# A change to a kernel

A Trainium2 kernel in raw Bass. Each change is traced through the code before it is run; then its result is given, and at the end why.

## The inputs

From the reference program:

~~~python
D_MODEL = 1024
BATCH = 1
SEQ = 512
DEPTH = 1
CHUNK = 64
RWKV_HEADS = 16
RWKV_HEAD_DIM = 64
RWKV_DIM = RWKV_HEADS * RWKV_HEAD_DIM
DECAY_LORA = 64
ICL_LORA = 64
GATE_LORA = 128
RWKV_COLS = 3 * RWKV_DIM + DECAY_LORA + ICL_LORA + GATE_LORA
RWKV_SPLITS = (RWKV_DIM, 2 * RWKV_DIM, 3 * RWKV_DIM, 3 * RWKV_DIM + DECAY_LORA, 3 * RWKV_DIM + DECAY_LORA + ICL_LORA)
GN_EPS = 64e-5
ATT_HQ = 16
ATT_HKV = 4
ATT_GROUP = ATT_HQ // ATT_HKV
ATT_DH = 64
WINDOW = 128
WINDOW_CHUNKS = WINDOW // CHUNK
Q_COLS = ATT_HQ * ATT_DH
KV_COLS = ATT_HKV * ATT_DH
QKV_COLS = Q_COLS + 2 * KV_COLS
N_BRANCH = 2
GATE_COLS = N_BRANCH * D_MODEL
IN_COLS = RWKV_COLS + QKV_COLS + GATE_COLS
D_FF = 2816
CONV_WIDTH = 3
RMS_EPS = 1e-6
NEG_INF = -1e30
kernel_name = 'hybrid_rwkv7_swa_sink_convffn'
_drawn_inputs = setup_inputs
def setup_inputs(seed: int = 0) -> dict:
    key = jax.random.key(seed)
    ks = jax.random.split(key, 32)
    f32 = jnp.float32
    L = DEPTH
    def nrm(k, shape, scale):
        return jax.random.normal(k, shape, f32) * scale
    return {
        'x': nrm(ks[0], (BATCH, SEQ, D_MODEL), 1.0),
        'norm1_g': 1.0 + nrm(ks[1], (L, D_MODEL), 0.05),
        'w_in': nrm(ks[2], (L, D_MODEL, IN_COLS), D_MODEL ** -0.5),
        'rwkv_mu': jax.random.uniform(ks[3], (L, RWKV_COLS), f32),
        'w0': jax.random.uniform(ks[4], (L, RWKV_DIM), f32, -6.0, 0.0),
        'w2': nrm(ks[5], (L, DECAY_LORA, RWKV_DIM), 0.1),
        'a0': nrm(ks[6], (L, RWKV_DIM), 0.5),
        'a2': nrm(ks[7], (L, ICL_LORA, RWKV_DIM), ICL_LORA ** -0.5),
        'g2': nrm(ks[8], (L, GATE_LORA, RWKV_DIM), GATE_LORA ** -0.5),
        'k_k': 0.85 + nrm(ks[9], (L, RWKV_DIM), 0.05),
        'k_a': 1.0 + nrm(ks[10], (L, RWKV_DIM), 0.05),
        'r_k': nrm(ks[11], (L, RWKV_HEADS, RWKV_HEAD_DIM), 0.1),
        'lnx_w': 1.0 + nrm(ks[12], (L, RWKV_DIM), 0.05),
        'lnx_b': nrm(ks[13], (L, RWKV_DIM), 0.02),
        'b_qkv': nrm(ks[14], (L, QKV_COLS), 0.02),
        'attn_sink': nrm(ks[15], (L, ATT_HQ), 1.0),
        'gate_b': nrm(ks[16], (L, GATE_COLS), 0.1),
        'w_proj_a': nrm(ks[17], (L, RWKV_DIM, D_MODEL), RWKV_DIM ** -0.5),
        'w_proj_b': nrm(ks[18], (L, Q_COLS, D_MODEL), Q_COLS ** -0.5),
        'w_out': nrm(ks[19], (L, D_MODEL, D_MODEL), D_MODEL ** -0.5),
        'norm2_g': 1.0 + nrm(ks[20], (L, D_MODEL), 0.05),
        'w_up': nrm(ks[21], (L, D_MODEL, 2 * D_FF), D_MODEL ** -0.5),
        'conv_w': nrm(ks[22], (L, CONV_WIDTH, 2 * D_FF), CONV_WIDTH ** -0.5),
        'conv_b': nrm(ks[23], (L, 2 * D_FF), 0.02),
        'w_down': nrm(ks[24], (L, D_FF, D_MODEL), D_FF ** -0.5),
        'normf_g': 1.0 + nrm(ks[25], (D_MODEL,), 0.05),
    }
def setup_inputs(seed=0):
    import zlib
    import numpy as np
    out = dict(_drawn_inputs(seed))
    spreads = {}
    factors = {'w2': 4.484,
     'k_k': 4.216,
     'k_a': 3.26,
     'lnx_w': 3.757,
     'lnx_b': 8.0,
     'b_qkv': 4.393,
     'attn_sink': 8.0,
     'gate_b': 4.425,
     'conv_b': 4.033}
    for name, (base, spread) in spreads.items():
        noise = np.random.default_rng([zlib.crc32(name.encode()), seed]).standard_normal(out[name].shape)
        drawn = base * np.exp(spread * noise) if base else spread * noise
        out[name] = __import__('jax').numpy.asarray(drawn.astype(out[name].dtype))
    for name, factor in factors.items():
        out[name] = (out[name] * factor).astype(out[name].dtype)
    return out
~~~

## The kernel

This version passes the check below. Parts that the changes do not touch are left out, as marked.

~~~python
from contextlib import ExitStack, contextmanager
import numpy as np
import concourse.bass as bass
from concourse import mybir
F32 = mybir.dt.float32
F32R = mybir.dt.float32r
F16 = mybir.dt.float16
U32 = mybir.dt.uint32
ALU = mybir.AluOpType
ACT = mybir.ActivationFunctionType
AX = mybir.AxisListType.X
P = 128
T = 512
D = 1024
KT = D // P
NT = T // P
C = 128
HD = 64
PAIRS = 8
DFF = 2816
FT = DFF // P
RW = 3328
QKV = 1536
AC = 64
# ... lines 25 to 28 left out
RAW, HL = 4, 2
N_AUX, N_QKV, N_RKV, N_GATE, N_PROJ, N_OUT, N_UP = 0, 2, 14, 38, 54, 70, 78
N_DOWN = N_UP + 2 * FT
N_END = N_DOWN + 3 * KT
DOWN_K = (8, 8, FT - 16)
PARAMS, N_PAR = {}, 0
# ... lines 35 to 37 left out
    PARAMS[_name] = (N_PAR, _n)
    N_PAR += _n
PAR_ROWS = (126, 88, 88)
class Chain:
    def __init__(self, eng, sem):
        self.eng, self.sem, self.base, self.k = eng, sem, 0, 0
    def __call__(self, ins):
        self.k += 1
        ins.then_inc(self.sem, 1)
# ... lines 47 to 55 left out
def build(nc, x, norm1_g, w_in, rwkv_mu, w0, w2, a0, a2, g2, k_k, k_a, r_k, lnx_w, lnx_b,
          b_qkv, attn_sink, gate_b, w_proj_a, w_proj_b, w_out, norm2_g, w_up, conv_w,
          conv_b, w_down, normf_g, out):
    with ExitStack() as ctx:
        def sb(name, shape, dt=F32):
            return ctx.enter_context(nc.sbuf_tensor(name, shape, dt))
        def sem(name):
            return ctx.enter_context(nc.semaphore(name))
        ident = sb("ident", [P, P])
# ... lines 65 to 78 left out
        eps_col = sb("eps_col", [P, 2])
        sink = sb("sink", [P, 8])
        lora = sb("lora", [P, D])
        g2s = sb("g2s", [P, D])
        lora_w_in = sb("lora_w_in", [P, T])
        lora_a_in = sb("lora_a_in", [P, T])
        lora_g_in = sb("lora_g_in", [P, T])
        raw = sb("raw", [P, RAW, KT, P])
        whi = sb("whi", [P, HL, KT, P], F32R)
# ... lines 88 to 93 stand in the diff
        K = 1024
        def size(shape, dt):
            return (int(np.prod(shape[1:])) * (2 if dt == F16 else 4) + 31) // 32 * 32
        def at(off, name, shape, dt=F32):
            assert off + size(shape, dt) <= arena_bytes, name
            return nc.alloc_sbuf_tensor_at(name, shape, dt, offset=base + off)
        def taker(off, end):
            place = [off]
            def take(name, shape, dt=F32):
                t = at(place[0], name, shape, dt)
                place[0] += size(shape, dt)
                assert place[0] <= end, name
                return t
            return take
        XHL, ZR, QR, KVR = 0, 32 * K, 80 * K, 96 * K
# ... lines 109 to 117 left out
        rows = at(QR + 4 * K, "rows", [P, 3, P])
        mixed = at(WR, "mixed", [P, 2, T])
        gst = at(WR + 4 * K, "gst", [P, 2, T])
        take = taker(WR + 8 * K, arena_bytes)
# ... lines 122 to 131 left out
        take = taker(KVR, arena_bytes)
# ... lines 133 to 145 left out
        take = taker(XHL, ZR)
# ... lines 147 to 159 left out
        up = take("up", [P, 4, HD])
        zp = take("zp", [P, 4, HD])
        state = take("state", [P, P])
        stm = take("stm", [P, P])
        lorap = take("lorap", [P, P])
# ... lines 165 to 171 stand in the diff
        yal = at(XHL + 16 * K, "yal", [P, KT, T], F32R)
        ybh = at(ZR + 16 * K, "ybh", [P, KT, T], F32R)
        ybl = at(ZR + 32 * K, "ybl", [P, KT, T], F32R)
        mh = at(ZR, "mh", [P, KT, T], F32R)
        ml = at(QR, "ml", [P, KT, T], F32R)
        gl = at(KVR, "gl", [P, 2, 2, T])
        gs = at(KVR + 28 * K + 8 * K, "gs", [P, 2, 2, T])
        ta = at(KVR + 8 * K, "ta", [P, 2, T])
        xblk = at(KVR + 12 * K, "xblk", [P, 2, NT, P])
        hh = at(ZR, "hh", [P, FT, T], F32R)
        hl = at(ZR + 2 * K * FT, "hl", [P, FT, T], F32R)
        X1 = ZR + 4 * K * FT
# ... lines 184 to 195 stand in the diff
        w_hi = sem("w_hi")
        w_lo = sem("w_lo")
        slot_done = sem("slot_done")
        ps_free = sem("ps_free")
# ... lines 200 to 204 left out
        rows_in = sem("rows_in")
# ... lines 206 to 232 left out
        pair_done = sem("pair_done")
# ... lines 234 to 284 left out
        yh_ready = sem("yh_ready")
        yl_ready = sem("yl_ready")
# ... lines 287 to 298 left out
        silu_ready = sem("silu_ready")
        h_ready = sem("h_ready")
        hh_ready = sem("hh_ready")
# ... lines 302 to 310 stand in the diff
        w_down_v = w_down[0].rearrange("(k p) c -> p k c", p=P)
        w_out_v = w_out[0].rearrange("(k p) c -> p k c", p=P)
        w_pa_v = w_proj_a[0].rearrange("(k p) c -> p k c", p=P)
        w_pb_v = w_proj_b[0].rearrange("(h k p) c -> h p k c", h=2, p=HD)
        w_q_v = w_in[0, :, RW:RW + D].rearrange("(k p) (h t c) -> h p k t c", p=P, h=2, c=HD)
        w_k_v = w_in[0, :, RW + D:RW + QKV].rearrange("(k p) (b h t c) -> b h p k t c", p=P, b=2,
                                                      h=2, c=HD)
        x_v = x[0].rearrange("(j p) c -> p j c", p=P)
        out_v = out[0].rearrange("(j p) c -> p j c", p=P)
        def flat(ap):
            return ap.rearrange("p a b -> p (a b)")
# ... lines 322 to 325 left out
        def _(sp):
            def load(n, b, pieces, reuse=True):
                if reuse:
                    sp.wait_ge(w_lo, n - 3)
                for dst, src in pieces:
                    sp.dma_start(dst, src).then_inc(loaded[b], 16)
            def by_k(b, src, kn=KT):
                h = kn // 2
                return [(raw[:, b, 0:h, :], src[:, 0:h]), (raw[:, b, h:kn, :], src[:, h:kn])]
            def by_col(b, lo, hi):
                return [(raw[:, b, :, 0:HD], lo), (raw[:, b, :, HD:P], hi)]
            for j in range(NT):
# ... lines 338 to 343 stand in the diff
                     reuse=n >= RAW)
            for u in range(4):
                b = (2 + u) % RAW
                kv, g = divmod(u, 2)
                load(N_QKV + 8 + u, b, by_col(b, w_k_v[kv][0][:, :, g, :], w_k_v[kv][1][:, :, g, :]))
            with sp.Fori(0, 6) as i:
                for u in range(4):
                    b = (2 + u) % RAW
# ... lines 352 to 357 left out
            with sp.Fori(0, 4) as i:
                for u in range(4):
                    b = (2 + u) % RAW
                    cols = bass.ts(i * 2 + u // 2, P)
# ... lines 362 to 371 left out
            with sp.Fori(0, FT // 2) as i:
                for u in range(4):
                    b = (2 + u) % RAW
                    src = w_up_v[:, :, (u % 2) * DFF:][:, :, bass.ts(i * 2 + u // 2, P)]
                    load(i * 4 + N_UP + u, b, by_k(b, src))
            with sp.Fori(0, 2) as i:
                for u in range(12):
                    b = (2 + u) % RAW
                    m, s = divmod(u, 3)
                    src = w_down_v[:, 8 * s:8 * s + DOWN_K[s], bass.ts(i * 4 + m, P)]
                    load(i * 12 + N_DOWN + u, b, by_k(b, src, DOWN_K[s]))
# ... lines 383 to 389 stand in the diff
        def _(pool):
            chain = Chain(pool, pool_chain)
# ... lines 392 to 396 left out
            diagonal(ident, 1.0)
            pool.wait_ge(pool_chain, chain.k)
            pool.memset(eps_col[:, 0:1], 1e-6).then_inc(consts, 1)
# ... lines 400 to 434 left out
            pool.memset(kc[HD:P, :, 0, :], 0.0).then_inc(consts, 1)
            pool.dma_start(lora[0:HD, :], w2[0]).then_inc(misc_in, 16)
            pool.dma_start(lora[HD:P, :], a2[0]).then_inc(misc_in, 16)
            pool.dma_start(g2s[:, :], g2[0]).then_inc(misc_in, 16)
            sv = attn_sink[0].rearrange("(half g ii b) -> b g ii half", half=2, g=2, ii=2)
            for b in range(2):
                for u in range(4):
                    g, ii = divmod(u, 2)
                    src = sv[b][g][ii:ii + 1].to_broadcast([HD, 2])
# ... lines 444 to 447 left out
            def gate_out(i, u):
                pool.wait_ge(ps_free, i * 2 + N_GATE + u + 1)
# ... lines 450 to 466 left out
            def to_chunk_end(n):
                k_p = z[:, bass.ds(n + 8, 1), :].rearrange("p a t -> p (a t)")
                pool.wait_ge(kmod_ready, n + 1)
                pool.tensor_tensor(k_p, z[:, bass.ds(n, 1), :].rearrange("p a t -> p (a t)"),
                                   kmod[:, :], ALU.mult).then_inc(rk_product, 1)
# ... lines 472 to 513 left out
            pool.wait_ge(pair_done, PAIRS)
# ... lines 515 to 530 left out
            pool.dma_start(gf[:, :], normf_g.rearrange("(o n) -> o n", o=1).to_broadcast([P, D]))\
                .then_inc(gf_in, 16)
            pool.wait_ge(gf_in, 16)
        @block.scalar
        def _(act):
            chain = Chain(act, act_chain)
            def split(n, b, hb, first=False):
                act.wait_ge(loaded[b], load_values(n, b))
# ... lines 539 to 544 stand in the diff
                              ("lb", lnx_b[0]), ("bg", gate_b[0])):
# ... lines 546 to 566 stand in the diff
                chain(act.activation(junk[:, :], xt[:, j, :], ACT.Square,
                                     accum_out=stat[:, j:j + 1]))
            act.activation(stat[:, 4:8], stat[:, 0:4], ACT.Sqrt, scale=1.0 / D,
                           bias=eps_col[:, 0:1]).then_inc(x_sq, 1)
            act.wait_ge(par_t, 1)
            act.activation(par[:, :], ps[7][:, 0:N_PAR], ACT.Copy).then_inc(par_ready, 1)
            act.wait_ge(par_ready, 1)
            split(0, 0, 0, first=True)
            split(1, 1, 1, first=True)
            for k in range(KT):
                act.wait_ge(x_t, k + 1)
                act.activation(xh[:, k, :], ps[2 + k % 4][:, :], ACT.Copy,
                               scale=col["g1"][:, k:k + 1]).then_inc(xh_ready, 1)
            def keep(dst, n, bank, mt):
                act.wait_ge(slot_done, n + 1)
                act.activation(dst, ps[bank][:, :], ACT.Copy, scale=omu[:, mt:mt + 1] if
                               isinstance(mt, int) else omu[:, bass.ds(mt, 1)]).then_inc(half_read, 1)
# ... lines 584 to 589 left out
            act.wait_ge(ps_free, 2)
# ... lines 591 to 593 left out
            def biased(dst, n, bank, func, bias):
                act.wait_ge(slot_done, n + 1)
                act.activation(dst, ps[bank][:, :], func, bias=bias).then_inc(ps_free, 1)
            oq = PARAMS["bq"][0]
            act.wait_ge(ps_free, N_QKV)
# ... lines 599 to 609 left out
            def window(c):
                act.activation(qc[:, :, :], q[:, :, bass.ds(c * AC, AC)], ACT.Copy,
                               scale=HD ** -0.5)
# ... lines 613 to 618 left out
            def values_back(c):
                act.wait_ge(vtok_ps, c + 1)
                act.activation(vtok[:, :, 0:4:3, :],
                               ps[4][:, 0:2 * P].rearrange("p (g h v) -> p g h v", g=2, h=2),
                               ACT.Copy).then_inc(vtok_ready, 1)
            def exponentials(c):
                act.wait_ge(sc_ready, c + 1)
                for u in range(8):
                    act.activation(sc[:, u, :], sc[:, u, :], ACT.Exp, bias=nmx[:, u:u + 1],
                                   accum_out=den[:, u:u + 1])
# ... lines 629 to 633 left out
            act.wait_ge(ps_free, N_RKV)
# ... lines 635 to 644 left out
            with act.Fori(1, 6) as i:
                for u in range(4):
                    rkv(i, u)
            act.wait_ge(ps_free, N_GATE)
            def attend(i, c, w, follow=2):
                def gate_tile(u):
                    n = i * 4 + N_GATE + 2 * w + u
# ... lines 652 to 657 stand in the diff
                        .then_inc(pt_ready, 1)
                if follow > 0:
                    exponentials(c + 1)
                split(i * 4 + N_GATE + 2 * w + 2, 2 * w, 0)
                gate_tile(0)
                if follow > 1:
                    window(c + 2)
                if follow > 0:
# ... lines 666 to 676 left out
            def key_square(n):
                act.activation(vfix[:, :], z[:, bass.ds(n + 16, 1), :], ACT.Copy)
                act.activation(t2[:, :], z[:, bass.ds(n + 8, 1), :], ACT.Square,
                               scale=pcol("kk", n)).then_inc(sq_ready, 1)
            def key_norm(n):
                act.wait_ge(ss_ps, n + 1)
                act.activation(knorm[:, :], ps[6][:, 0:2 * NT], ACT.Sqrt).then_inc(norm_ready, 1)
# ... lines 684 to 691 stand in the diff
                               bias=whalf[:, bass.ds(n, 1)]).then_inc(tanh_ready, 1)
            def rate_tanh(n):
                act.wait_ge(lora_ps, n * 2 + 2)
                act.activation(t1[:, :], ps[7][:, :], ACT.Tanh, scale=0.5,
                               bias=ahalf[:, bass.ds(n, 1)]).then_inc(tanh_ready, 1)
            def exponentials_of(n, par2):
# ... lines 698 to 703 left out
                act.activation(ei[:, :], t0[:, :], ACT.Exp, scale=-1.0).then_inc(exps_ready, 1)
                table(ACT.Sqrt)
            def norm_head(d):
                act.wait_ge(out_ps, d + 1)
                act.activation(ysb[:, :], ps[6][:, :], ACT.Copy).then_inc(y_copied, 1)
            def norm_square(d):
                act.wait_ge(yc_ready, d + 1)
                act.activation(ysq[:, :], ysb[:, :], ACT.Square).then_inc(ysq_ready, 1)
# ... lines 712 to 715 left out
            def copies(n, d):
# ... lines 717 to 719 left out
                act.activation(n1[:, :, :, :], gb[:, :, :, 0:C], ACT.Copy).then_inc(n1_ready, 1)
# ... lines 721 to 723 left out
                act.activation(flat(btok), ps[0][:, :], ACT.Copy).then_inc(tok_ready, 1)
                act.activation(flat(ktok), ps[1][:, :], ACT.Copy).then_inc(tok_ready, 1)
            def group(t, g):
                return t[:, 2 * g:2 * g + 2].rearrange("p j h t -> p (j h t)")
            def invert(n, par2, d, following=True):
                for lv in range(LEVELS):
# ... lines 730 to 738 left out
                    if lv == 3:
                        act.wait_ge(rk_product, n + 1)
                        act.activation(z[:, bass.ds(n + 8, 1), :], z[:, bass.ds(n + 8, 1), :],
                                       ACT.Copy, scale=pcol("rk", n)).then_inc(rk_ready, 1)
# ... lines 743 to 746 left out
                for g in range(2):
                    act.wait_ge(r_ps, n * 2 + g + 1)
                    act.activation(v1[:, 2 * g:2 * g + 2].rearrange("p j h t -> p (j h t)"),
                                   ps[2 * g][:, :], ACT.Copy).then_inc(r_ready, 1)
# ... lines 751 to 768 left out
            key_square(1)
            invert(0, 0, None)
            with act.Fori(0, 3) as i:
# ... lines 772 to 785 stand in the diff
                    if u % 2 == 0:
                        act.wait_ge(gate_in[u // 2], i * 32 + 32)
                        act.activation(flat(gs[:, u // 2]), flat(gl[:, u // 2]), ACT.Sigmoid)\
                            .then_inc(gate_ready, 1)
                    split(n + 2, u % RAW, u % 2)
                    if u % 2:
                        act.wait_ge(mix_ready, m + 1)
                        act.activation(mh[:, bass.ds(m, 1), :], ta[:, u // 2, :], ACT.Copy)\
                            .then_inc(mh_ready, 1)
            with act.Fori(0, 2) as i:
                for u in range(4):
                    n, m = i * 4 + N_OUT + u, i * 4 + u
                    split(n + 2, u % RAW, u % 2)
                    act.wait_ge(slot_done, n + 1)
# ... lines 800 to 805 stand in the diff
            for k in range(KT):
                act.wait_ge(xs_ready, k + 1)
                act.activation(xnh[:, k, :], sq1[:, k % 2, :], ACT.Copy,
                               scale=col["gn2"][:, k:k + 1]).then_inc(xnh_ready, 1)
            with act.Fori(0, FT // 2) as i:
                for u in range(4):
# ... lines 812 to 815 left out
                    act.activation(c[:, :], ps[u % 2][:, :], ACT.Identity,
                                   scale=par[:, bass.ds(j + (PARAMS["cw2"][0] + half), 1)],
                                   bias=par[:, bass.ds(j + (PARAMS["cb"][0] + half), 1)])\
                        .then_inc(half_read, 1)
                    if u % 2 == 0:
                        act.wait_ge(ps_free, n + 1)
                        act.activation(cg[:, :], cg[:, :], ACT.Silu).then_inc(silu_ready, 1)
                    else:
# ... lines 824 to 842 stand in the diff
            def split(n, b, hb):
                dve.wait_ge(w_hi, n + 1)
                dve.tensor_tensor(flat(wlo[:, hb]), flat(raw[:, b]), flat(whi[:, hb]).bitcast(F32),
                                  ALU.subtract).then_inc(w_lo, 1)
            def lo_part(dst, src, hi, s, k):
                dve.tensor_tensor(dst, src, hi.bitcast(F32), ALU.subtract).then_inc(s, k)
# ... lines 849 to 866 left out
            def shift(dst, n, bank, mt):
                dve.wait_ge(half_read, n + 1 if isinstance(n, int) and n < 2 else n - (N_RKV - 2) + 1)
                dve.scalar_tensor_tensor(dst[:, 1:T], ps[bank][:, 0:T - 1],
                                         par[:, bass.ds(mt + om, 1)], dst[:, 1:T], ALU.mult,
                                         ALU.add).then_inc(ps_free, 1)
# ... lines 872 to 878 left out
            def maxima(c):
                mask = notfirst[:, bass.ds(c * AC, P)].unsqueeze(1).to_broadcast([P, 4, P])
                dve.wait_ge(scores_ps, c + 1)
                for g in range(2):
                    last = dve.tensor_tensor(sc[:, 4 * g:4 * g + 4, :],
# ... lines 884 to 898 left out
            def rkv(i, u):
                n, m = i * 4 + N_RKV + u, i * 4 + u
                split(n + 2, u % RAW, u % 2)
                dst = z[:, m:m + 1, :] if isinstance(m, int) else z[:, bass.ds(m, 1), :]
                shift(dst.rearrange("p a t -> p (a t)"), n, u % 2, m)
            dve.wait_ge(ps_free, N_RKV)
# ... lines 905 to 1025 left out
            def invert(n, d, following=True):
                for lv in range(LEVELS):
# ... lines 1028 to 1033 left out
                    for g in range(2):
                        yg = yy[:, 2 * g:2 * g + 2].rearrange("p j h t -> p (j h) t")
                        dve.wait_ge(y_ps, n * (2 * LEVELS) + (2 * lv + g + 1))
                        dve.tensor_tensor(yg, ps[2 * g][:, :].rearrange("p (u t) -> p u t", t=C),
                                          yg if lv else
                                          ident16[:, :].unsqueeze(1).to_broadcast([P, 4, C]),
                                          ALU.add).then_inc(y_ready, 1)
# ... lines 1041 to 1048 left out
                for g in range(2):
                    dve.wait_ge(n_ps, n * 2 + g + 1)
                    dve.tensor_tensor(xf[:, 2 * g:2 * g + 2].rearrange("p j h t -> p (j h t)"),
                                      ps[2 * g][:, :],
                                      xx[:, 2 * g:2 * g + 2].rearrange("p j h t -> p (j h t)"),
                                      ALU.add).then_inc(xf_ready, 1)
            def scan(d, par2, pieces):
                pieces = list(pieces)
                def fill():
                    if pieces:
                        pieces.pop(0)()
                dve.memset(state[:, :], 0.0)
                dve.memset(stm[:, :], 0.0).then_inc(s_ready, 1)
                for j in range(NT):
                    dve.wait_ge(z_ps, d * NT + j + 1)
                    dve.tensor_copy(zp[:, 0:4:3, :],
                                    ps[4 + j % 2][:, 0:P].rearrange("p (h v) -> p h v", h=2))\
                        .then_inc(z_ready, 1)
                    fill()
                    dve.wait_ge(u_ps, d * NT + j + 1)
                    dve.tensor_copy(up[:, 0:4:3, :],
                                    ps[5 - j % 2][:, 0:P].rearrange("p (h v) -> p h v", h=2))\
                        .then_inc(u_ready, 1)
                    fill()
                    if j < NT - 1:
                        dve.wait_ge(s_ps, d * (NT - 1) + j + 1)
                        chain(dve.scalar_tensor_tensor(state[:, :], state[:, :],
                                                       dtot[:, par2, j:j + 1],
                                                       ps[4 + j % 2][:, 0:P], ALU.mult, ALU.add))
                        dve.scalar_tensor_tensor(stm[:, :], state[:, :], em[:, par2, j + 1:j + 2],
                                                 headones[:, :], ALU.mult, ALU.mult)\
                            .then_inc(s_ready, 1)
                        fill()
                for piece in pieces:
                    piece()
# ... lines 1084 to 1098 left out
            value_tokens(0)
            invert(0, None)
            with chain.loop(3, 2 * CHAINED) as i:
# ... lines 1102 to 1119 stand in the diff
                    split(n + 2, u % RAW, u % 2)
                    dve.wait_ge(slot_done, n + 1)
                    if u % 2 == 0:
                        dve.wait_ge(gate_ready, m + 1)
                        dve.tensor_tensor(ta[:, u // 2, :], ps[0][:, :], gs[:, u // 2, 0, :],
                                          ALU.mult).then_inc(ps_free, 1)
                    else:
                        dve.tensor_tensor(gs[:, u // 2, 1, :], ps[1][:, :], gs[:, u // 2, 1, :],
                                          ALU.mult).then_inc(ps_free, 1)
                        dve.wait_ge(ps_free, n + 1)
                        dve.tensor_tensor(ta[:, u // 2, :], ta[:, u // 2, :], gs[:, u // 2, 1, :],
                                          ALU.add).then_inc(mix_ready, 1)
# ... lines 1132 to 1135 left out
            with dve.Fori(0, 2) as i:
                for u in range(4):
                    n, m = i * 4 + N_OUT + u, i * 4 + u
                    split(n + 2, u % RAW, u % 2)
                    dve.wait_ge(ps_free, n + 1)
# ... lines 1141 to 1158 left out
            with chain.loop(FT // 2, 4) as i:
                for u in range(4):
# ... lines 1161 to 1168 left out
                    dve.scalar_tensor_tensor(
                        c[:, 2:T], ps[u % 2][:, 0:T - 2],
                        par[:, bass.ds(j + (PARAMS["cw0"][0] + half), 1)], c[:, 2:T],
                        ALU.mult, ALU.add).then_inc(ps_free, 1)
                    if u % 2:
                        dve.wait_ge(ps_free, n + 1)
                        dve.wait_ge(silu_ready, j + 1)
                        dve.tensor_tensor(cv[:, :], cv[:, :], cg[:, :], ALU.mult)\
                            .then_inc(h_ready, 1)
                        dve.wait_ge(hh_ready, j + 1)
# ... lines 1179 to 1203 stand in the diff
                        before_last=None, ready=None):
                pe.wait_ge(w_lo, n + 1)
                if first and tile_n is not None:
                    pe.wait_ge(ps_free, tile_n - 1)
                for k in range(kn):
# ... lines 1209 to 1215 left out
                    ins = pe.matmul(ps[bank][:, :], wlo[:, hb, k, :], hi(k), start=False,
                                    stop=last and k == kn - 1)
                ins.then_inc(slot_done, 1)
            pe.wait_ge(consts, 1)
            pe.wait_ge(rows_in, 16 * 21)
            o = 0
            for i, n in enumerate(PAR_ROWS):
                ins = pe.transpose(ps[7][:, o:o + n], rows[0:n, i, :], ident[0:n, 0:n])
                o += n
            ins.then_inc(par_t, 1)
            pe.wait_ge(x_scaled, NT)
            for k in range(KT):
                if k >= 4:
                    pe.wait_ge(xl_ready, k - 3)
                for j in range(NT):
                    ins = pe.transpose(ps[2 + k % 4][:, j * P:(j + 1) * P],
                                       xt[:, j, k * P:(k + 1) * P], ident[:, :])
                ins.then_inc(x_t, 1)
# ... lines 1234 to 1245 left out
            def attention_scores(c):
                pe.wait_ge(win_in, c + 1)
                for g in range(2):
                    for ii in range(2):
                        t = 4 * g + 2 * ii
                        ins = pe.matmul(ps[2 + g][:, ii * 2 * P:(ii + 1) * 2 * P],
                                        flat(qc[:, t:t + 2, :]), flat(kc[:, g, :, :]),
                                        start=True, stop=True)
                ins.then_inc(scores_ps, 1)
            def values(c):
                pe.wait_ge(vwin_in, c + 1)
                for g in range(2):
                    ins = pe.transpose(ps[4][:, g * P:(g + 1) * P], vc[:, g, :], ident[:, :])
                ins.then_inc(vtok_ps, 1)
# ... lines 1260 to 1264 left out
            def attend(i, c, w, last=False):
                n = i * 4 + N_GATE + 2 * w
                pe.wait_ge(probs_ready, c + 1)
                for u in range(8):
                    ins = pe.transpose(ps[5 + u // 4][:, (u % 4) * P:(u % 4 + 1) * P],
# ... lines 1270 to 1356 left out
            def invert(n, d, following=True):
# ... lines 1358 to 1420 left out
                for g in range(2):
                    pe.wait_ge(r_ready, n * 2 + g + 1)
                    for u in range(4):
                        j, h = 2 * g + u // 2, u % 2
                        ins = pe.matmul(ps[2 * g][:, u * C:(u + 1) * C], v1[:, j, h, :],
                                        xx[:, j, h, :], start=True, stop=True)
                    ins.then_inc(n_ps, 1)
            def scan(d, par2):
                pe.wait_ge(s_ready, d * NT + 1)
                for j in range(NT):
                    v_h = [flat(vp[:, j, 2 * h:2 * h + 2, :]) for h in range(2)]
                    z_h = [flat(zp[:, 2 * h:2 * h + 2, :]) for h in range(2)]
                    u_h = [flat(up[:, 2 * h:2 * h + 2, :]) for h in range(2)]
                    zb, ub, yb = ps[4 + j % 2][:, 0:P], ps[5 - j % 2][:, 0:P], \
                        ps[6][:, j * C:(j + 1) * C]
                    for h in range(2):
                        pe.matmul(zb, gk[:, j, h, 0:C], v_h[h], start=h == 0, stop=False)
                    if j:
                        pe.wait_ge(s_ready, d * NT + j + 1)
                    pe.matmul(zb, ar[:, par2, j, 0:C], stm[:, :], start=False, stop=True)\
                        .then_inc(z_ps, 1)
                    pe.matmul(yb, stm[:, :], ar[:, par2, j, C:2 * C], start=True, stop=False)
                    for h in range(2):
                        pe.matmul(yb, v_h[h], gk[:, j, h, C:2 * C], start=False, stop=False)
                    pe.wait_ge(z_ready, d * NT + j + 1)
                    pe.matmul(ub, xf[:, j, 0, :], z_h[0], start=True, stop=False)
                    pe.matmul(ub, xf[:, j, 1, :], z_h[1], start=False, stop=True)\
                        .then_inc(u_ps, 1)
                    if j < NT - 1:
                        pe.matmul(zb, ktok[:, j, :], vp[:, j, 0:4:3, :], start=True, stop=False)
                    pe.wait_ge(u_ready, d * NT + j + 1)
                    if j < NT - 1:
                        pe.matmul(zb, btok[:, j, :], up[:, 0:4:3, :], start=False, stop=True)\
                            .then_inc(s_ps, 1)
                    pe.matmul(yb, u_h[0], gb[:, j, 0, C:2 * C], start=False, stop=False)
                    ins = pe.matmul(yb, u_h[1], gb[:, j, 1, C:2 * C], start=False, stop=True)
                ins.then_inc(out_ps, 1)
# ... lines 1458 to 1473 left out
            pe.wait_ge(xf_ready, 2 * PAIRS)
# ... lines 1475 to 1480 left out
            with pe.Fori(0, 4) as i:
                for u in range(4):
                    n = i * 4 + N_PROJ + u
                    hi, lo = ((yah, yal), (ybh, ybl))[u % 2]
                    product(n, u % 2, u % 2, xs(hi), xs(lo), tile_n=n,
                            ready=(lambda k: pe.wait_ge(yl_ready, 4 * u + k // 2 + 1))
                            if u < 2 else None)
            with pe.Fori(0, 2) as i:
                for u in range(4):
                    n, m = i * 4 + N_OUT + u, i * 4 + u
                    def residual():
                        pe.wait_ge(xblk_in[u % 2], (i * 2 + u // 2) * 16 + 16)
                        for j in range(NT):
                            pe.matmul(ps[u % 2][:, j * P:(j + 1) * P], xblk[:, u % 2, j, :],
                                      ident[:, :], start=False, stop=False)
# ... lines 1496 to 1499 left out
            with pe.Fori(0, FT // 2) as i:
                for u in range(4):
# ... lines 1502 to 1507 stand in the diff
                    m, s = divmod(u, 3)
                    product(n, u % 2, m % 2, lambda k: hh[:, 8 * s + k, :],
                            lambda k: hl[:, 8 * s + k, :], kn=DOWN_K[s], first=s == 0,
# ... lines 1511 to 1524 stand in the diff
def kernel(**inputs):
    import concourse.bacc as bacc
# ... lines 1527 to 1537 left out
~~~

## The check

Each version is built for the chip and then run in the instruction-level simulator with its race detector on. The run must end, and the outputs must be finite and agree with the reference within bounds. A version can fail by a data race, a semaphore race, a deadlock, NaN or inf, wrong values, a read of memory that it has not written, or a refusal by the build. The simulator fills memory that was never written with NaN and refuses most reads of bytes that still belong to an earlier tile. The race detector takes semaphore waits and drains, with what follows from them, as order. Queue order serves between TensorE's matmuls and transposes, except in the row-tile case below; on another engine it does not order a compute instruction's write after an earlier compute instruction's read, whatever the distance. It also counts as data races, when nothing orders them, two engines on one PSUM bank and 32-partition quadrant, reads included; two matmuls from different row tiles of one tiling mode into one bank and quadrant; and two Pool instructions in which different Q7 cores both read or both write the same 16 partitions, the cores being counted from each operand's start partition. A wait on an engine's compute instruction covers its earlier compute instructions. Most reads of SBUF or PSUM bytes last written under another tensor's name are refused, padding included.

## Change 1, to the kernel above

~~~diff
--- before.py
+++ after.py
@@ -88,6 +88,7 @@
         wlo = sb("wlo", [P, HL, KT, P], F32R)
         stat = sb("stat", [P, 16])
         carrier = sb("carrier", [P, 8])
+        spare = sb("spare", [P, 1])
         arena_bytes = (nc.sbuf_top - nc.sbuf_base - 64) // 32 * 32
         arena = sb("arena", [P, arena_bytes // 4])
         base = nc.lookup_mloc(arena).addr
@@ -165,7 +166,6 @@
         g2p = take("g2p", [P, P])
         knorm = take("knorm", [P, 2 * NT])
         ystd = take("ystd", [P, 2 * NT])
-        spare = take("spare", [P, 1])
         em = take("em", [P, 2, NT])
         dtot = take("dtot", [P, 2, NT])
         yah = at(XHL, "yah", [P, KT, T], F32R)
@@ -184,12 +184,15 @@
         x1 = at(X1, "x1", [P, KT, T])
         sq1 = at(X1 + 16 * K, "sq1", [P, 2, T])
         rs1 = at(X1 + 20 * K, "rs1", [P, T])
+        ot = at(X1 + 16 * K, "ot", [P, 2, T])
+        junk2 = at(X1 + 23 * K, "junk2", [P, NT, P])
+        ysums = at(X1 + 22 * K, "ysums", [P, NT, KT])
         xnh = at(XHL, "xnh", [P, KT, T], F32R)
         xnl = at(XHL + 16 * K, "xnl", [P, KT, T], F32R)
         cg = at(X1 + 22 * K, "cg", [P, T])
         cv = at(X1 + 24 * K, "cv", [P, T])
         gf = at(X1 + 26 * K, "gf", [P, D])
-        yt = at(ZR, "yt", [P, NT, D])
+        yt = at(XHL, "yt", [P, NT, D])
         gates = nc.dram_tensor("gates_scratch", (16, P, T), F32, kind="Internal").ap()
         ps = [ctx.enter_context(nc.psum_tensor(f"ps{b}", [P, T], F32)) for b in range(8)]
         loaded = [sem(f"loaded{b}") for b in range(RAW)]
@@ -302,9 +305,11 @@
         hl_ready = sem("hl_ready")
         gf_in = sem("gf_in")
         y_t = sem("y_t")
+        y_gained = sem("y_gained")
+        ysum_ready = sem("ysum_ready")
         y_sq = sem("y_sq")
         y_rms = sem("y_rms")
-        out_ready = sem("out_ready")
+        out_ready = [sem(f"out_ready{e}") for e in range(2)]
         stored = sem("stored")
         w_in_v = w_in[0].rearrange("(k p) c -> p k c", p=P)
         w_up_v = w_up[0].rearrange("(k p) c -> p k c", p=P)
@@ -338,6 +343,21 @@
                 sp.dma_start(xt[:, j, :], x_v[:, j, :]).then_inc(x_in[j], 16)
             for n in range(2):
                 load(n, n, by_k(n, w_in_v[:, :, 3 * D + n * P:3 * D + (n + 1) * P]), reuse=False)
+            o = PARAMS["bq"][0]
+            bq, bk = b_qkv[0][0:D], b_qkv[0][D:QKV]
+            bqv = bq.rearrange("(h t d) -> h t d", h=2, d=HD)
+            bkv = bk.rearrange("(b h t d) -> b h t d", b=2, h=2, d=HD)
+            for h in range(2):
+                dst = rows[:, 0, h * HD:(h + 1) * HD]
+                sp.dma_start(dst[o:o + 8], bqv[h]).then_inc(rows_in, 16)
+                sp.dma_start(dst[o + 8:o + 10], bkv[0][h]).then_inc(rows_in, 16)
+                sp.dma_start(dst[o + 10:o + 12], bkv[1][h]).then_inc(rows_in, 16)
+            for i in range(3):
+                src = conv_w[0][i].rearrange("(n p) -> n p", p=P)
+                dst = rows[(i % 2) * 44:(i % 2) * 44 + 44, 1 + i // 2, :]
+                sp.dma_start(dst, src).then_inc(rows_in, 16)
+            sp.dma_start(rows[44:88, 2, :], conv_b[0].rearrange("(n p) -> n p", p=P))\
+                .then_inc(rows_in, 16)
             for t in range(8):
                 n = N_QKV + t
                 load(n, n % RAW, by_col(n % RAW, w_q_v[0][:, :, t, :], w_q_v[1][:, :, t, :]),
@@ -383,7 +403,7 @@
             for n in range(N_END, N_END + 2):
                 load(n, n % RAW, by_k(n % RAW, w_down_v[:, 0:2, 0:P], 2))
             for j in range(NT):
-                sp.wait_ge(out_ready, j + 1)
+                sp.wait_ge(out_ready[j % 2], j // 2 + 1)
                 sp.dma_start(out_v[:, j, :], yt[:, j, :]).then_inc(stored, 16)
             sp.wait_ge(stored, 16 * NT)
         @block.gpsimd
@@ -539,6 +559,8 @@
                 if not first:
                     act.wait_ge(slot_done, n - 1)
                 act.activation(flat(whi[:, hb]), flat(raw[:, b]), ACT.Copy).then_inc(w_hi, 1)
+            def table(func):
+                act.activation(spare[:, :], eps_col[:, 0:1], func)
             for name, src in (("g1", norm1_g[0]), ("gn2", norm2_g[0]), ("mu", rwkv_mu[0]),
                               ("w0", w0[0]), ("a0", a0[0]), ("kk", k_k[0]), ("ka", k_a[0]),
                               ("rk", r_k[0].rearrange("h d -> (h d)")), ("lw", lnx_w[0]),
@@ -546,21 +568,6 @@
                 o, n = PARAMS[name]
                 act.dma_start(rows[o:o + n, 0, :], src.rearrange("(n p) -> n p", p=P))\
                     .then_inc(rows_in, 16)
-            o = PARAMS["bq"][0]
-            bq, bk = b_qkv[0][0:D], b_qkv[0][D:QKV]
-            bqv = bq.rearrange("(h t d) -> h t d", h=2, d=HD)
-            bkv = bk.rearrange("(b h t d) -> b h t d", b=2, h=2, d=HD)
-            for h in range(2):
-                dst = rows[:, 0, h * HD:(h + 1) * HD]
-                act.dma_start(dst[o:o + 8], bqv[h]).then_inc(rows_in, 16)
-                act.dma_start(dst[o + 8:o + 10], bkv[0][h]).then_inc(rows_in, 16)
-                act.dma_start(dst[o + 10:o + 12], bkv[1][h]).then_inc(rows_in, 16)
-            for i in range(3):
-                src = conv_w[0][i].rearrange("(n p) -> n p", p=P)
-                dst = rows[(i % 2) * 44:(i % 2) * 44 + 44, 1 + i // 2, :]
-                act.dma_start(dst, src).then_inc(rows_in, 16)
-            act.dma_start(rows[44:88, 2, :], conv_b[0].rearrange("(n p) -> n p", p=P))\
-                .then_inc(rows_in, 16)
             act.wait_ge(consts, 1)
             for j in range(NT):
                 act.wait_ge(x_in[j], 16)
@@ -652,6 +659,8 @@
                     act.wait_ge(gst_free[u], c + 1)
                     biased(gst[:, u, :], n, u, ACT.Identity,
                            par[:, bass.ds(i * 4 + og + 2 * w + u, 1)])
+                if follow == 0:
+                    table(ACT.Sqrt)
                 act.wait_ge(pt_ps, c + 1)
                 for g in range(2):
                     act.activation(flat(pt[:, 4 * g:4 * g + 4, :]), ps[5 + g][:, :], ACT.Copy)\
@@ -684,8 +693,6 @@
             def key_norm_back(n):
                 act.wait_ge(kn_ps, n + 1)
                 act.activation(kqn[:, :], ps[6][:, :], ACT.Copy).then_inc(kqn_ready, 1)
-            def table(func):
-                act.activation(spare[:, :], eps_col[:, 0:1], func)
             def decay_tanh(n):
                 act.wait_ge(lora_ps, n * 2 + 1)
                 act.activation(t0[:, :], ps[5][:, :], ACT.Tanh, scale=0.5,
@@ -772,14 +779,20 @@
                 step(i * 2 + 1, 1)
                 step(i * 2 + 2, 0)
             step(PAIRS - 1, 1, following=False)
+            def hi_part(dst, src, i):
+                act.activation(flat(dst[:, 2 * i:2 * i + 2]), flat(src[:, 2 * i:2 * i + 2]),
+                               ACT.Copy).then_inc(yh_ready, 1)
+            act.wait_ge(pair_done, 4)
+            for i in range(2):
+                hi_part(yah, z, i)
             norm_head(PAIRS - 1)
             norm_square(PAIRS - 1)
             deviation(PAIRS - 1)
             act.wait_ge(pair_done, PAIRS)
-            for dst, src in ((yah, z), (ybh, q)):
-                for i in range(4):
-                    act.activation(flat(dst[:, 2 * i:2 * i + 2]), flat(src[:, 2 * i:2 * i + 2]),
-                                   ACT.Copy).then_inc(yh_ready, 1)
+            for i in range(2, 4):
+                hi_part(yah, z, i)
+            for i in range(4):
+                hi_part(ybh, q, i)
             with act.Fori(0, 4) as i:
                 for u in range(4):
                     n, m = i * 4 + N_PROJ + u, i * 2 + u // 2
@@ -800,6 +813,7 @@
                     act.activation(x1[:, bass.ds(m, 1), :], ps[u % 2][:, :], ACT.Copy)
                     act.wait_ge(acc_ready, m + 1)
                     act.activation(sq1[:, 0, :], ps[u % 2][:, :], ACT.Square).then_inc(ps_free, 1)
+            table(ACT.Sqrt)
             act.wait_ge(tot_ps, 1)
             act.activation(rs1[:, :], ps[2][:, :], ACT.Sqrt, scale=1.0 / D, bias=eps_col[:, 0:1])\
                 .then_inc(rms_ready, 1)
@@ -824,19 +838,29 @@
                         act.wait_ge(h_ready, j + 1)
                         act.activation(hh[:, bass.ds(j, 1), :], cv[:, :], ACT.Copy)\
                             .then_inc(hh_ready, 1)
-            with act.Fori(0, 2) as i:
-                for u in range(12):
-                    split(i * 12 + N_DOWN + u + 2, u % RAW, u % 2)
-            for j in range(NT):
-                act.wait_ge(y_t, j + 1)
-                for h in range(2):
-                    chain(act.activation(sq1[:, 0, :], ps[2 + 2 * (j % 2) + h][:, :], ACT.Square,
-                                         accum_out=stat[:, 2 * j + h:2 * j + h + 1]))
-                act.activation(stat[:, 8 + j:9 + j], stat[:, 2 * j:2 * j + 1], ACT.Identity,
-                               bias=stat[:, 2 * j + 1:2 * j + 2]).then_inc(y_sq, 1)
-                act.wait_ge(y_sq, 2 * j + 1)
-                act.activation(stat[:, 8 + j:9 + j], stat[:, 8 + j:9 + j], ACT.Sqrt, scale=1.0 / D,
-                               bias=eps_col[:, 0:1]).then_inc(y_sq, 1)
+            def squares(t):
+                act.wait_ge(y_t, t + 1)
+                if t:
+                    act.wait_ge(y_sq, t)
+                for j in range(NT):
+                    ins = act.activation(junk2[:, j, :], ps[2 + t % 2][:, j * P:(j + 1) * P],
+                                         ACT.Square, accum_out=ysums[:, j, t:t + 1])
+                ins.then_inc(y_sq, 1)
+            table(ACT.Sqrt)
+            for u in range(24):
+                split(N_DOWN + u + 2, u % RAW, u % 2)
+                if u % 12 in (3, 6, 9):
+                    squares(u // 3 - 1)
+                if u % 12 == 11:
+                    squares(u // 3)
+            act.wait_ge(ysum_ready, 1)
+            act.activation(stat[:, 4:8], stat[:, 0:4], ACT.Sqrt, scale=1.0 / D,
+                           bias=eps_col[:, 0:1]).then_inc(y_rms, 1)
+            act.wait_ge(ysum_ready, 2)
+            act.wait_ge(y_gained, KT)
+            for j in (1, 3):
+                act.activation(yt[:, j, :], yt[:, j, :], ACT.Copy, scale=stat[:, 8 + j:9 + j])\
+                    .then_inc(out_ready[1], 1)
         @block.vector
         def _(dve):
             chain = Chain(dve, dve_chain)
@@ -1102,18 +1126,22 @@
                 step(i * 2 + 1, 1)
                 step(i * 2 + 2, 0)
             step(PAIRS - 1, 1, following=False)
-            scan(PAIRS - 1, 1, [])
+            def y_lo(t, i):
+                dst, src, hi = ((yal, z, yah), (ybl, q, ybh))[t]
+                dve.wait_ge(yh_ready, 4 * t + i + 1)
+                lo_part(flat(dst[:, 2 * i:2 * i + 2]), flat(src[:, 2 * i:2 * i + 2]),
+                        flat(hi[:, 2 * i:2 * i + 2]), yl_ready, 1)
+            scan(PAIRS - 1, 1, [lambda: y_lo(0, 0), lambda: y_lo(0, 1)])
             centre(PAIRS - 1)
             add_bonus(PAIRS - 1)
             deviations(PAIRS - 1)
             scaled_output(PAIRS - 1)
             with_bonus(PAIRS - 1)
             gated(PAIRS - 1)
-            for t, (dst, src, hi) in enumerate(((yal, z, yah), (ybl, q, ybh))):
+            for t in range(2):
                 for i in range(4):
-                    dve.wait_ge(yh_ready, 4 * t + i + 1)
-                    lo_part(flat(dst[:, 2 * i:2 * i + 2]), flat(src[:, 2 * i:2 * i + 2]),
-                            flat(hi[:, 2 * i:2 * i + 2]), yl_ready, 1)
+                    if t or i >= 2:
+                        y_lo(t, i)
             with dve.Fori(0, 4) as i:
                 for u in range(4):
                     n, m = i * 4 + N_PROJ + u, i * 2 + u // 2
@@ -1179,25 +1207,38 @@
                         dve.tensor_tensor(hl[:, bass.ds(j, 1), :], cv[:, :],
                                           hh[:, bass.ds(j, 1), :].bitcast(F32),
                                           ALU.subtract).then_inc(hl_ready, 1)
+            dve.wait_ge(gf_in, 16)
+            def gained(t, b):
+                dve.wait_ge(y_t, t + 1)
+                cols = bass.ds(t * P, P)
+                ins = dve.tensor_tensor(yt[:, :, cols],
+                                        ps[2 + b][:, :].rearrange("p (j c) -> p j c", c=P),
+                                        gf[:, cols].unsqueeze(1).to_broadcast([P, NT, P]),
+                                        ALU.mult)
+                ins.then_inc(y_gained, 1)
             with dve.Fori(0, 2) as i:
                 for u in range(12):
                     n = i * 12 + N_DOWN + u
                     split(n + 2, u % RAW, u % 2)
+                    if u in (3, 6, 9):
+                        gained(i * 4 + u // 3 - 1, (u // 3 - 1) % 2)
                     if u % 3 == 2:
                         m = i * 4 + u // 3
                         xm = x1[:, bass.ds(m, 1), :]
                         dve.wait_ge(slot_done, n + 1)
-                        dve.tensor_tensor(xm, xm, ps[(u // 3) % 2][:, :], ALU.add)\
+                        dve.tensor_tensor(ot[:, (u // 3) % 2, :].unsqueeze(1), xm,
+                                          ps[(u // 3) % 2][:, :].unsqueeze(1), ALU.add)\
                             .then_inc(ps_free, 1)
-            dve.wait_ge(gf_in, 16)
-            for j in range(NT):
-                dve.wait_ge(y_sq, 2 * j + 2)
-                chain(dve.reciprocal(stat[:, 12 + j:13 + j], stat[:, 8 + j:9 + j]))
-                for h in range(2):
-                    last = dve.scalar_tensor_tensor(
-                        yt[:, j, h * T:(h + 1) * T], ps[2 + 2 * (j % 2) + h][:, :],
-                        stat[:, 12 + j:13 + j], gf[:, h * T:(h + 1) * T], ALU.mult, ALU.mult)
-                last.then_inc(out_ready, 1)
+                gained(i * 4 + 3, 1)
+            dve.wait_ge(y_sq, KT)
+            dve.tensor_reduce(stat[:, 0:4], ysums[:, :, :], AX, ALU.add).then_inc(ysum_ready, 1)
+            dve.wait_ge(y_rms, 1)
+            dve.reciprocal(stat[:, 8:12], stat[:, 4:8]).then_inc(ysum_ready, 1)
+            dve.wait_ge(ysum_ready, 2)
+            dve.wait_ge(y_gained, KT)
+            for j in (0, 2):
+                dve.tensor_scalar(yt[:, j, :], yt[:, j, :], stat[:, 8 + j:9 + j], None, ALU.mult)\
+                    .then_inc(out_ready[0], 1)
         @block.tensor
         def _(pe):
             def product(n, hb, bank, hi, lo, kn=KT, first=True, last=True, tile_n=None,
@@ -1502,6 +1543,12 @@
                     n = i * 4 + N_UP + u
                     product(n, u % 2, u % 2, xs(xnh), xs(xnl), tile_n=n,
                             ready=(lambda k: pe.wait_ge(xnl_ready, k + 1)) if u == 0 else None)
+            def turn_output(t, b):
+                pe.wait_ge(ps_free, t + (N_DOWN + 1))
+                for j in range(NT):
+                    ins = pe.transpose(ps[2 + b][:, j * P:(j + 1) * P],
+                                       ot[:, b, j * P:(j + 1) * P], ident[:, :])
+                ins.then_inc(y_t, 1)
             with pe.Fori(0, 2) as i:
                 for u in range(12):
                     n = i * 12 + N_DOWN + u
@@ -1511,14 +1558,9 @@
                             last=s == 2, tile_n=i * 4 + N_DOWN + m,
                             ready=(lambda k: pe.wait_ge(hl_ready, 8 * s + k + 1)) if m == 0
                             else None)
-            pe.wait_ge(ps_free, N_DOWN + KT)
-            for j in range(NT):
-                if j >= 2:
-                    pe.wait_ge(out_ready, j - 1)
-                for k in range(KT):
-                    ins = pe.transpose(ps[2 + 2 * (j % 2) + k // 4][:, (k % 4) * P:(k % 4 + 1) * P],
-                                       x1[:, k, j * P:(j + 1) * P], ident[:, :])
-                ins.then_inc(y_t, 1)
+                    if s == 0 and m:
+                        turn_output(i * 4 + m - 1, (m - 1) % 2)
+                turn_output(i * 4 + 3, 1)
 _INS = ["x", "norm1_g", "w_in", "rwkv_mu", "w0", "w2", "a0", "a2", "g2", "k_k", "k_a", "r_k",
         "lnx_w", "lnx_b", "b_qkv", "attn_sink", "gate_b", "w_proj_a", "w_proj_b", "w_out",
         "norm2_g", "w_up", "conv_w", "conv_b", "w_down", "normf_g"]
~~~

### Trace

1. The hunks, in order.
- `spare` moves from the arena taker to its own SBUF tensor.
- New arena views: `ot` at X1+16K, `junk2` at X1+23K, `ysums` at X1+22K. `yt` moves from ZR to XHL.
- New semaphores `y_gained` and `ysum_ready`; `out_ready` becomes a pair.
- Ten `rows` loads move from the act queue to sp, and the store waits alternate.
- `table` is defined earlier and called in three more places.
- `hi_part` for `yah` pairs 0 and 1 starts at `pair_done` 4; `y_lo(0,0)` and `y_lo(0,1)` become pieces of the last DVE scan.
- Output tail: ACT `squares`, DVE `gained`, the add into `ot`, PE `turn_output` on banks 2 and 3, then scaling split between DVE and ACT.

2. `rows_in` is waited for at 16*21. The `for name, src` list gives one increment per name. The moved block gives 6 for the biases, 3 for `conv_w` and 1 for `conv_b`, so 10. Moving them changes no count, and the full total is waited for, so mixing two issuing queues cannot satisfy it early. The destinations are unchanged.

3. `spare` is written only by ACT, reads `eps_col`, and nothing reads it. SBUF growth is one small column, so no sum is needed.

4. Does `yt` at XHL overwrite something live? It covers 16 KiB, the bytes of `xnh`, whose last readers are the up products on PE. The first `gained` waits `y_t` 1, which a later PE transpose increments. Closed. Its readers use the name `yt`, all written by `gained`: 8 column blocks of 128.

5. `ot` covers X1+16K to 20K, the bytes of `sq1`. Its last reads feed `xnh` and the low part, long before the down products. `junk2` covers X1+23K to 25K, across `cg` and `cv`. The last `cv` read increments `hl_ready` to 22, and the s=2, k=5 product of tile 0 waits 8*2+5+1 = 22; `y_t` 1 comes behind that. `ysums` is 4*8*4 = 128 bytes at 22K, apart from `junk2`, and its 32 columns are all written by `accum_out` under that name before `tensor_reduce`.

6. Loop indices. ACT calls `squares` at u = 3, 6, 9, 11, 15, 18, 21, 23 with t = 0, 1, 2, 3, 4, 5, 6, 7. DVE calls `gained` at u = 3, 6, 9 and at the end of each trip, t = 0 to 3 and 4 to 7, with b = 0, 1, 0, 1. PE turns t = 0, 1, 2 behind the s=0 products of m = 1, 2, 3, and 3 at the trip end. All three agree on bank 2 + t%2.

7. Can the tail deadlock? At u=3 PE runs product 3, whose low weights were split two slots earlier, then waits `ps_free` N_DOWN+1, given by the DVE add at u=2. Then `y_t` becomes 1, and `squares(0)` and `gained(0)` proceed. At u=11 the add follows product 11, PE turns tile 3, and `gained(3)` follows. No cycle. The second trip repeats with t from 4.

8. Are `ot` and banks 2 and 3 reused safely by PE and DVE? Tile 2 is added into `ot` slot 0 at u=8; DVE has passed `gained(1)`, which waited `y_t` 2, so transpose 0 has read slot 0. `turn_output(2)` waits `ps_free` for tile 2, incremented behind `gained(0)`. For ACT, the DVE split at u=8 waits for ACT's split at u=8, which follows `squares(0)` at u=3; the add follows that. So PE overwrites bank 2 after both readers. Closed.

9. Are the two readers ordered against each other? ACT has `act.wait_ge(y_t, t + 1)` then reads `ps[2 + t % 2][:, j * P:(j + 1) * P]` four times. DVE has `dve.wait_ge(y_t, t + 1)` then reads `ps[2 + b][:, :]`. For t=0 both wait `y_t` 1 and both read bank 2 on all 128 partitions. ACT's other wait is `y_sq`, its own semaphore; DVE has none on `y_sq` until `y_sq` KT after the loop.

10. Could the split handshake order them? At u=3 ACT does split N_DOWN+5, incrementing `w_hi`, then `squares(0)`. DVE waits for that same `w_hi`, subtracts, then does `gained(0)`. The increment precedes `squares(0)`, so it does not cover it. In reverse, ACT's waits ahead of `squares(0)` are `loaded`, `slot_done` for product 3 and `y_t`; product 3 needs `w_lo` of an earlier slot, and none needs `gained(0)`. The same holds at t=1 (bank 3, u=6) and t=7, where DVE and ACT both wake on `y_t` 8. The pair is unordered. The Trainium skill's PSUM page says ScalarE and VectorE reads on one bank and quadrant collide too, and that they must be guarded by bank and quadrant. The old tail had DVE wait `y_sq` 2j+2 before reading, and that wait went away.

11. The early `hi_part` writes XHL to XHL+8K, and `y_lo` writes `yal` from XHL+16K, while the last scan still uses `up`, `zp`, `state`, `stm` from the taker on XHL. Their offsets depend on the left-out lines 147 to 159, so this stays undecided.

12. End of the tail: `ysum_ready` goes 1 then 2 from DVE; `reciprocal` follows `y_rms`; ACT waits `ysum_ready` 2 and `y_gained` 8 before rows 1 and 3, and DVE does the same before rows 0 and 2. The stores wait `out_ready[j % 2]` at 1 or 2, each fed by one engine. Values are right: the squares over 8 column blocks sum to the row's total, and the gain is applied before the scale.

13. Forecast. Step 11 is only possible; step 9 is an unordered bank access by ACT and DVE on every schedule, with no count or operand fault ahead of it in the printed lines. A data race report on PSUM bank 2 at `squares(0)` against `gained(0)` is expected.

Verdict before the run: it fails with a data race (chance of passing: 4 in 100).

### Result

The version failed with a data race.

~~~text
PsumBankConflict: PSUM bank conflict (core 0): DVE READ(ps2) and the earlier Activation READ(ps2) both use PSUM bank 2, partitions 0-31, and nothing orders them: the earlier instruction is Activation instruction #770 and engine DVE is only synchronized with Activation instructions through #766.
Prior Instruction I-2276 : ACT Activation out=[dt.float32@junk2_122_set+384:[[512, 128], [1, 128]], dt.float32@ysums_123_set+24:[[32, 128], [1, 1]]] in=[dt.float32@ps2_set+384:[[512, 128], [1, 128]], 0, 1, 0] func=ActivationFunctionType.Square  update:S[y_sq]++1
Current Instruction I-4039 : DVE TensorTensor out=[dt.float32@yt_129_set:R[DVE_tmp_4046][[4096, 128], [1024, 4], [1, 128]]] in=[dt.float32@ps2_set:[[512, 128], [1, 512]], dt.float32@gf_128_set:R[DVE_tmp_4044][[1024, 128], [0, 4], [1, 128]]] op=AluOpType.mult  update:S[y_gained]++1
~~~

## Trying a fix

Steps 9 and 10 found this. Activation #770 is the last square of `squares(0)` (offset 384, `update:S[y_sq]`); the DVE TensorTensor is `gained(0)`, both on `ps2`. DVE is synchronized only through Activation #766. `gained` has to wait for `y_sq` t+1 in every call.

~~~diff
--- before.py
+++ after.py
@@ -1210,4 +1210,5 @@
             dve.wait_ge(gf_in, 16)
             def gained(t, b):
+                dve.wait_ge(y_sq, t + 1)
                 dve.wait_ge(y_t, t + 1)
                 cols = bass.ds(t * P, P)
~~~

Each `squares(t)` raises `y_sq` once, to t+1, so every DVE read of banks 2 and 3 follows the ACT reads. ACT waits for `y_sq` t before its next increment, so the new count is unambiguous. No cycle forms: `squares(t)` needs `y_t` and splits that precede `gained(t)`, and DVE's split and add come before that call too. The left-out layout behind step 11 and a later fault in the output tail remain the main risks. Chance of passing: 88 in 100.

The patched version passed the check.

The run confirms that the added wait clears the report and that no later fault shows in the simulator; the patched version was not run on a chip. The patch cures the fault. It gives up only the chance for `gained(t)` to read ahead of or beside `squares(t)`, and keeps the rest of the change. The `y_t` wait left in `gained` is now implied. A wait on `y_gained` in ACT's `squares` could order the pair the other way.

## Why change 1 failed

Two engines on one PSUM bank and quadrant must be ordered, reads included: the rule comes from the stated check and the Trainium skill's PSUM page. In the kernel before the change, `dve.wait_ge(y_sq, 2 * j + 2)` did this.

A chip can be harmed too: the PSUM page measured ScalarE and VectorE reads colliding, with an error status and mostly wrong data. This kernel was not run on a chip.

The trace in hindsight. The forecast before the run of the change was right, by the right cause. Steps 9 and 10 decided it, and the report fell on the pair that step 13 named.

The counts hold when recounted: 11 names plus 10 loads give 21; 8*2 + 5 + 1 = 22; `ysums` is 128 bytes.

Step 11 rested on left-out lines. The patched version keeps that early `hi_part` and `y_lo` and passed, so no overlap was reported in the simulator; the offsets are still not printed. The same pass supports steps 5, 7 and 8 for the simulator only, and for 7 and 8 with the added wait in place.

To carry over. When two engines read one PSUM bank on the same 32-partition quadrant, check that a wait, or a chain of waits through other engines, orders the two readers: a shared wait on the producer can start ScalarE and VectorE on the same bank together. Look also for a wait on the other reader that the rewritten tail dropped.
